# A change to a kernel

A Trainium2 kernel in raw Bass. Each change is traced through the code before it is run; then its result is given, and at the end why.

## The inputs

From the reference program:

~~~python
D_MODEL = 1024
BATCH = 1
SEQ = 1024
DEPTH = 1
DEC_BATCH = 8
DEC_SEQ = 1
PAST_LEN = 4096
PAGE_SIZE = 128
RET_HEADS = 4
RET_DK = 128
RET_DV = 256
FOX_HEADS = 8
FOX_HD = 64
RET_QK_W = RET_HEADS * RET_DK
RET_V_W = RET_HEADS * RET_DV
FOX_W = FOX_HEADS * FOX_HD
D_FF = 2816
CONV_W = 3
CHUNK = 128
Q_BLOCK = 128
ROPE_BASE = 10000.0
LN_EPS = 1e-5
GN_EPS = 1e-5
ALPHA = (2 * DEPTH) ** 0.25
BETA = (8 * DEPTH) ** -0.25
IN_SPLITS = (RET_QK_W, RET_QK_W, RET_V_W, RET_V_W, FOX_W, FOX_W, FOX_W, FOX_HEADS, D_MODEL, D_MODEL)
IN_COLS = sum(IN_SPLITS)
kernel_name = 'hybrid_retention_fox_convffn_step'
~~~

The reference program's inputs, by name, type and shape:

~~~text
x_prompt: float32 [1, 1024, 1024]
x_sample: float32 [8, 1, 1024]
cache_k: float32 [1, 320, 128, 8, 64]
cache_v: float32 [1, 320, 128, 8, 64]
cache_logf: float32 [1, 320, 128, 8]
state_ret: float32 [1, 8, 4, 128, 256]
state_conv: float32 [1, 8, 2, 2816]
page_table: int32 [8, 32]
w_in: float32 [1, 1024, 6664]
b_f: float32 [1, 8]
ret_gn_w: float32 [1, 1024]
ret_gn_b: float32 [1, 1024]
w_pa: float32 [1, 1024, 1024]
w_pb: float32 [1, 512, 1024]
w_o: float32 [1, 1024, 1024]
ln1_w: float32 [1, 1024]
ln1_b: float32 [1, 1024]
w_up: float32 [1, 1024, 2816]
w_gate: float32 [1, 1024, 2816]
conv_w: float32 [1, 3, 2816]
conv_b: float32 [1, 2816]
w_down: float32 [1, 2816, 1024]
ln2_w: float32 [1, 1024]
ln2_b: float32 [1, 1024]
~~~

## The kernel

This version passes the check below. Parts that the changes do not touch are left out, as marked.

~~~python
from contextlib import ExitStack
import numpy as np
import concourse.bass as bass
from concourse import mybir
F32 = mybir.dt.float32
F32R = mybir.dt.float32r
BF16 = mybir.dt.bfloat16
I32 = mybir.dt.int32
ACT = mybir.ActivationFunctionType
ALU = mybir.AluOpType
AX = mybir.AxisListType
P = 128
D = 1024
SEQ = 1024
NS = 8
T = SEQ + NS
KD = D // P
NCH = 3
TC = T // NCH
RH, DK, DV = 4, 128, 256
FH, HD = 8, 64
NPG, PG = 32, 128
# ... lines 23 to 28 left out
QB = SEQ // P
C_RQ, C_RK, C_RV, C_RG = 0, 512, 1024, 2048
C_FQ, C_FK, C_FV, C_FF, C_GA, C_GB = 3072, 3584, 4096, 4608, 4616, 5640
RING = 2
ds = bass.ds
def chunk(n):
    return slice(n * TC, (n + 1) * TC)
# ... lines 36 to 48 left out
def job(base, parity, local):
    return base + local, (parity + local) % RING
def load_weight(g, eng, jb, src, kt=KD, m=P):
    j, slot = jb
    wait_apart(eng, g.w_split, j + 1, g.mm_chunk)
    eng.dma_start(g.w_raw[slot][:, 0:kt, 0:m], src).then_inc(g.w_land[slot], 16)
def split_hi(g, act, jb, kt=KD, m=P):
    j, slot = jb
    act.wait_ge(g.w_land[slot], (j - slot) * (16 // RING) + 16)
    act.wait_ge(g.mm_chunk, NCH * (j + 1))
    act.activation(g.w_hi[slot][:, 0:kt, 0:m], g.w_raw[slot][:, 0:kt, 0:m], ACT.Copy).then_inc(g.w_rounded, 1)
def split_lo(g, dve, jb, kt=KD, m=P):
    j, slot = jb
    dve.wait_ge(g.w_rounded, j + 1)
    dve.tensor_tensor(g.w_lo[slot][:, 0:kt, 0:m], g.w_raw[slot][:, 0:kt, 0:m],
                      g.w_hi[slot][:, 0:kt, 0:m].bitcast(F32), ALU.subtract).then_inc(g.w_split, 1)
def product(g, pe, jb, xh, xl, kt=KD, m=P, before=None, ready=None, after=None):
    j, slot = jb
    pe.wait_ge(g.w_split, RING + j + 1)
    for n in range(NCH):
        pe.wait_ge(g.bank_free[n], j + 1)
        if before:
            before(n)
        for k in range(kt):
            if ready and n == 0:
                ready(k)
            for i, (w, x) in enumerate(((g.w_hi, xh), (g.w_hi, xl), (g.w_lo, xh))):
                mm = pe.matmul(g.bank[n][0:m, 0:TC], w[slot][:, k, 0:m], x[:, k, chunk(n)],
                               start=(k == 0 and i == 0), stop=(k == kt - 1 and i == 2))
# ... lines 78 to 83 stand in the diff
    bf16 = bf16 or mybir.dt.np(BF16)
    f = np.float32
    c = {}
    i = np.arange(P)
    c["ident"] = np.eye(P, dtype=f)
# ... lines 89 to 97 left out
    lg = np.log(1.0 - 2.0 ** (-5.0 - np.arange(RH, dtype=np.float64)))
    rel = i[None, :] - i[:, None]
    intra = np.where(rel[:, None, :] >= 0, np.exp(lg[None, :, None] * np.maximum(rel, 0)[:, None, :]), 0.0)
    hc = np.zeros((RH, P, 2 * P + 4))
# ... lines 102 to 115 left out
def prepare(nc, g, a, c, o):
    with ExitStack() as ctx:
        sb = lambda n, s, d=F32: ctx.enter_context(nc.sbuf_tensor(n, s, d))
        sem = lambda n: ctx.enter_context(nc.semaphore(n))
# ... lines 120 to 139 left out
        bank = g.bank
        sums = [*bank[0:NCH], bank[4]]
        x_in = a["x_prompt"].rearrange("a (t p) d -> (a t) p d", p=P)
        with nc.Block() as block:
            @block.sync
            def _(sp):
                sp.dma_start(g.ident[:], c["ident"]).then_inc(const_land, 16)
                with sp.Fori(0, QB // STAGES) as it:
                    for u in range(STAGES):
                        sp.wait_ge(x_turned, it * (2 * STAGES) + 2 * u + 2)
                        sp.dma_start(stage[u][:], x_in[ds(it * STAGES + u, 1)].rearrange("a p d -> (a p) d")).then_inc(x_land[u], 16)
# ... lines 151 to 161 left out
            def _(pe):
                pe.nop().then_inc(x_turned, 2 * STAGES)
                pe.nop().then_inc(g.mm_chunk, NCH * RING)
                pe.wait_ge(const_land, 16)
                def turn(q, u, rows_n):
                    for half in range(2):
                        pe.wait_ge(x_split, q * 2 + half + 1)
                        for k in range(4):
                            mm = pe.transpose(bank[2 * (u % 2) + half][:, k * P:k * P + rows_n],
                                              stage[u][0:rows_n, (4 * half + k) * P:(4 * half + k + 1) * P],
                                              g.ident[0:rows_n, 0:rows_n])
                        mm.then_inc(x_turned, 1)
# ... lines 174 to 179 left out
                for n in range(4):
# ... lines 181 to 183 left out
                    for h in range(4):
                        mm = pe.transpose(bank[4 + n][:, h * P:(h + 1) * P], view[:, 4 * hg + h, :], g.ident[:])
                    mm.then_inc(rows_turned, 1)
# ... lines 187 to 189 left out
                for f in range(FT):
                    mm = pe.transpose(bank[3][:, f * 20:(f + 1) * 20], conv_rows[:, f * P:(f + 1) * P], g.ident[0:20, 0:20])
                mm.then_inc(conv_turned, 1)
                pe.wait_ge(const_land, 64)
                for n in range(4):
# ... lines 195 to 199 left out
                    for h in range(4):
                        pe.matmul(sums[n][:, h * P:(h + 1) * P], later_row[:], row_t[:, s, 4 * hg + h, :], start=True, stop=False)
                        mm = pe.matmul(sums[n][:, h * P:(h + 1) * P], total_b[s][:, 4 * hg + h, :], later_page[:], start=False, stop=True)
# ... lines 203 to 280 left out
def fox(nc, g, a, c, o):
    with ExitStack() as ctx:
        sb = lambda n, s, d=F32: ctx.enter_context(nc.sbuf_tensor(n, s, d))
        sem = lambda n: ctx.enter_context(nc.semaphore(n))
# ... lines 285 to 298 left out
        bank = g.bank
# ... lines 300 to 318 left out
        with nc.Block() as block:
# ... lines 320 to 345 left out
            def _(pe):
                with pe.Fori(0, NIT) as it:
                    for u in range(2):
# ... lines 349 to 354 left out
                        for t in range(QB + 1):
# ... lines 356 to 360 left out
                            mm = pe.transpose(b[0:n, P:2 * P], vT[:, t * P:t * P + n], g.ident[:])
                            if t == QB:
                                mm = pe.transpose(b[0:n, 2 * P:3 * P], q_new_t[:], g.ident[:])
# ... lines 364 to 368 left out
                        def qk(s):
                            i, r = s // 2, s % 2
                            pe.wait_ge(expd, pair * STEPS + s + 1)
                            for piece in range(0, i + 1, 4):
# ... lines 373 to 377 left out
                                mm = pe.matmul(out[:, 0:n * P], q2[:, r, i * P:(i + 1) * P], k2[:, r, piece * P:(piece + n) * P],
                                               start=False, stop=not last, skip_group_check=True)
                                if last:
                                    mm = pe.matmul(out[:, (n - 1) * P:n * P], ident_b[:], causal[:],
                                                   start=False, stop=True, skip_group_check=True)
                            mm.then_inc(logits, 1)
                        def turn_prob(s):
                            i = s // 2
                            pe.wait_ge(expd, pair * STEPS + s + 3)
                            for part in range(1 if i < 4 else 2):
                                done = pair * STEPS + s if part == 0 else pair * len(LONG) + LONG.index(s)
                                pe.wait_ge(pt_out[part], done + 1)
                                for n, blk in enumerate(range(4 * part, min(i + 1, 4 * part + 4))):
                                    mm = pe.transpose(bank[part][:, n * P:(n + 1) * P], prob[s % 2][:, blk * P:(blk + 1) * P], g.ident[:])
                                mm.then_inc(pt[part], 1)
                        def values(s):
# ... lines 394 to 398 left out
                            for blk in range(i + 1):
                                mm = pe.matmul(bank[2][:, 0:HD], prob_t[s % 2][:, blk, :], kv[u][:, blk, 1, r * HD:(r + 1) * HD],
# ... lines 401 to 419 left out
                for t in range(QB + 1):
                    n = P if t < QB else NS
                    mm = pe.transpose(bank[3][0:n, t * FH:(t + 1) * FH], g.lf[:, t * P:t * P + n], g.ident[0:FH, 0:FH])
                mm.then_inc(lf_turned, 1)
            @block.scalar
            def _(act):
# ... lines 426 to 428 left out
                with act.Fori(0, NIT) as it:
                    for u in range(2):
                        pair = it * 2 + u
                        j0 = it * 6 + 1 + 3 * u
# ... lines 433 to 448 left out
                        for t in range(QB + 1):
# ... lines 450 to 452 left out
                            if t == QB:
                                act.activation(g.knew[:, ds(pair * P, P)], b[0:NS, 0:P], ACT.Copy)
                                act.activation(g.vnew[:, ds(pair * P, P)], b[0:NS, P:2 * P], ACT.Copy)
                                act.activation(g.qnew[:, ds(pair * P, P)], b[0:NS, 2 * P:3 * P], ACT.Copy).then_inc(turned_out, 1)
                            else:
                                act.activation(kv[u][:, t, :, :], b[:, 0:2 * P].rearrange("p (w e) -> p w e", w=2), ACT.Copy).then_inc(turned_out, 1)
# ... lines 459 to 468 left out
                        for s in range(STEPS):
                            if s + 1 < STEPS:
                                softmax(s + 1)
                            if s in LONG:
                                n = s // 2 + 1 - 4
                                act.wait_ge(pt[1], pair * len(LONG) + LONG.index(s) + 1)
                                act.activation(prob_t[s % 2][:, 4:4 + n, :], bank[1][:, 0:n * P].rearrange("p (b t) -> p b t", t=P), ACT.Copy).then_inc(pt_out[1], 1)
# ... lines 476 to 483 left out
            def _(dve):
# ... lines 485 to 501 left out
                with dve.Fori(0, NIT) as it:
                    for u in range(2):
                        pair = it * 2 + u
                        j0 = it * 6 + 1 + 3 * u
                        for w in range(3):
# ... lines 507 to 514 left out
                            for n in range(NCH):
# ... lines 516 to 525 left out
                                ins.then_inc(g.bank_free[n], 1)
                        for n in range(NCH):
                            chunk_ready(g, dve, j0 + 2, n)
                            dve.tensor_copy(vT[:, chunk(n)], bank[n][:, 0:TC]).then_inc(g.bank_free[n], 1)
# ... lines 530 to 551 left out
def fo_copy(g, act, pair, i, fo_turned, fo_out, fo_stored, foT):
    if i == 0:
        act.wait_ge(fo_stored, pair * 16)
    act.wait_ge(fo_turned, pair * QB + i + 1)
    act.activation(foT[:, i * P:(i + 1) * P], g.bank[7][:, 0:P], ACT.Copy).then_inc(fo_out, 1)
# ... lines 557 to 566 stand in the diff
    return range(sum(counts[:e]), sum(counts[:e + 1]))
def share(total, parts, e):
    return range(total * e // parts, total * (e + 1) // parts)
def retain(nc, g, a, c, o):
    with ExitStack() as ctx:
        sb = lambda n, s, d=F32: ctx.enter_context(nc.sbuf_tensor(n, s, d))
        sem = lambda n: ctx.enter_context(nc.semaphore(n))
# ... lines 574 to 587 left out
        cos, sin = sb("cos", [P, T]), sb("sin", [P, T])
        hc = sb("head_const", [P, 2 * P + 4])
        gn = sb("group_norm_cols", [P, 2, 2])
        rqT, rkT = sb("rq_t", [P, T]), sb("rk_t", [P, T])
        rvT = sb("rv_t", [P, 2, T])
        t1, t2 = sb("rot_cos", [P, TC]), sb("rot_sin", [P, TC])
        krows = sb("rk_rows", [P, QB + 1, P])
        vrows = sb("rv_rows", [P, QB + 1, DV])
# ... lines 596 to 603 left out
        sg = [t1, t2]
        bank = g.bank
# ... lines 606 to 610 left out
            sem(n) for n in ("dec_shifted", "dec_prob", "dec_summed", "dec_pv", "dec_normed", "dec_turned", "dec_fos_out", "dec_fos_stored"))
        inv_ready, setup, new_stored, pages_land = sem("dec_inv_ready"), sem("ret_setup"), sem("new_stored"), sem("pages_land")
        rot_part, rot = sem("rot_part"), sem("rot")
        rows_t, rows_out = sem("rows_turned"), sem("rows_out")
        qd_done, ik, ik_out, st_new = sem("qd_done"), sem("ik"), sem("inner_out"), sem("state_new")
# ... lines 616 to 629 stand in the diff
            with eng.Fori(0, RH - 1) as h:
                body(h, False)
            body(RH - 1, True)
        with nc.Block() as block:
            @block.sync
            def _(sp):
# ... lines 636 to 643 left out
                def load_q(n, u):
                    sp.dma_start(qb[u][:], g.q_dram[ds(n, 1), :].to_broadcast([P, FH * HD])).then_inc(qb_land[u], 16)
                def page_ids(n, q):
                    at = ds(n * NPG + q * (SLOTS * GRP), SLOTS * GRP)
                    return nc.values_load_multi_w_load_instructions(pages[0:1, at], [mybir.EngineType.SP],
                                                                    min_val=0, max_val=POOL - 1)[1]
                def load_group(ring, land, used, cache, n, q, slot, ids):
                    sp.wait_ge(used, n * NG + q * SLOTS + slot + 1)
                    for p in range(GRP):
                        page = cache[ds(ids[slot * GRP + p], 1)].rearrange("n r h e -> (n r) (h e)")
                        sp.dma_start(ring[slot][:, p, :], page).then_inc(land[slot], 16)
# ... lines 655 to 657 left out
                with sp.Fori(0, NG // SLOTS) as q:
                    ids = page_ids(0, q)
                    for slot in range(SLOTS):
                        load_group(keys, k_land, k_used, ck, 0, q, slot, ids)
                def period(n):
                    with sp.Fori(0, NG // SLOTS) as q:
                        key_ids, value_ids = page_ids(n + 1, q), page_ids(n, q)
                        for slot in range(SLOTS):
                            load_group(keys, k_land, k_used, ck, n + 1, q, slot, key_ids)
                            load_group(vals, v_land, v_used, cv, n, q, slot, value_ids)
                with sp.Fori(0, RH - 1) as h:
# ... lines 669 to 683 left out
                for j in range(FH // 2):
                    sp.dma_start(g.fo_dram[j, :, SEQ:T], fos[:, j, :]).then_inc(fos_stored, 16)
                sp.wait_ge(fos_stored, 16 * (FH // 2))
            @block.gpsimd
            def _(pool):
                def all_max(n):
                    wait_apart(pool, maxed, n + 1, g.mm_chunk)
# ... lines 691 to 697 left out
                def body(h, last):
                    pool.wait_ge(gated, h * 6)
                    pool.dma_start(hc[:], c["head_const"][ds(h, 1)].rearrange("a p c -> (a p) c")).then_inc(hc_land, 16)
# ... lines 701 to 706 left out
                    pool.dma_start(st_s[:], a["state_ret"].rearrange("a b h d e -> d (a h) b e")[:, ds(h, 1)].rearrange("d a b e -> d (a b) e")).then_inc(s_land, 16)
                    pool.wait_ge(hc_land, h * 48 + 48)
                    pool.wait_ge(rot, h * 6 + 3)
# ... lines 710 to 719 left out
                    if not last:
                        for j in range(NJ + 1, NJ + 6):
# ... lines 722 to 725 left out
            def _(pe):
                def cache_values(n, u, i, first):
                    slot = i % SLOTS
# ... lines 729 to 731 left out
                    pe.wait_ge(v_land[slot], n * (NG // SLOTS * GRP * 16) + (i // SLOTS + 1) * GRP * 16)
                    for p in range(GRP):
                        for j in range(4):
                            mm = pe.matmul(bank[7][32 * j:32 * j + 2, 0:P], score[u][:, i * GRP + p, 2 * j:2 * j + 2],
                                           vals[slot][:, p, j * P:(j + 1) * P], start=(first and p == 0), stop=False)
                    mm.then_inc(v_used, 1)
                def cache_tail(n, u):
# ... lines 739 to 742 left out
                    for j in range(4):
                        mm = pe.matmul(bank[7][32 * j:32 * j + 2, P:P + 1], psum_p[u][:, 2 * j:2 * j + 2],
                                       ones_col[:], start=True, stop=True)
                    mm.then_inc(pv, 1)
# ... lines 747 to 750 left out
                for w in range(4):
                    product(g, pe, job(J0, 1, w), g.xh, g.xl)
                pe.wait_ge(setup, 1)
                def body(h, last):
                    def values_a(e):
                        for i in take(VALUES_A, e):
                            cache_values(h * 2, 0, i, i == 0)
                    def values_b(e):
                        for i in take(VALUES_B_LAST if last else VALUES_B, e):
                            cache_values(h * 2 + 1, 1, i, i == 0)
                    def ending(n):
                        if n == 0:
# ... lines 763 to 784 stand in the diff
                        pe.wait_ge(ik_out, h * QB + t + 1)
                        if t >= 1:
                            pe.wait_ge(st_new, h * QB + t)
                        if t >= 2:
                            pe.wait_ge(o_out, h * NB + t - 1)
                        mm = pe.matmul(b[:, 0:DV], inner[:, t, :], vrows[:, t, :], start=True, stop=(t == 0))
                        if t:
                            mm = pe.matmul(b[:, 0:DV], qd[:, t, :], state[t % 3][:], start=False, stop=True)
                        mm.then_inc(o_mm, 1)
                    for t in range(QB):
                        pe.wait_ge(rows_out, h * NB + max(t + 1, NB if t == 0 else 0))
                        if t >= 2:
                            pe.wait_ge(ik_out, h * QB + t - 1)
                            pe.wait_ge(st_new, h * QB + t - 1)
# ... lines 799 to 804 stand in the diff
                            values_a(15 + t)
                        if t == QB - 2:
# ... lines 807 to 818 stand in the diff
                        pe.wait_ge(s_new, h * NS + b_ + 1)
# ... lines 820 to 829 stand in the diff
                        for e in range(2):
# ... lines 831 to 842 stand in the diff
            @block.scalar
            def _(act):
# ... lines 845 to 881 stand in the diff
                        act.wait_ge(rows_t, h * NB + t + 1)
                        if t < QB:
                            act.activation(krows[:, t, :], b[:, 0:P], ACT.Copy, scale=hc[:, KDEC])
# ... lines 885 to 902 stand in the diff
                        n = P if t < QB else NS
                        b = bank[3] if t % 2 == 0 else bank[6]
                        act.wait_ge(rn_t, h * NB + t + 1)
# ... lines 906 to 931 stand in the diff
            def _(dve):
                def cache_logits(n, u, i):
                    if i < NG:
                        slot = i % SLOTS
                        if i == 0:
                            dve.wait_ge(qb_land[u], wide_count(n, u))
                        dve.wait_ge(k_land[slot], n * (NG // SLOTS * GRP * 16) + (i // SLOTS + 1) * GRP * 16)
                        dve.tensor_tensor(keys[slot][:], keys[slot][:], qb[u][:].unsqueeze(1).to_broadcast([P, GRP, FH * HD]), ALU.mult).then_inc(k_mult, 1)
                    if i >= 1:
                        slot = (i - 1) % SLOTS
                        dve.wait_ge(k_mult, n * NG + i)
                        dve.tensor_reduce(score[u][:, (i - 1) * GRP:i * GRP, :],
                                          keys[slot][:].rearrange("p g (h e) -> p g h e", e=HD), AX.X, ALU.add).then_inc(k_used, 1)
                def wide_count(n, u):
                    return (n - u) * 8 + 16
                def cache_max(n, u):
# ... lines 948 to 953 left out
                    dve.tensor_tensor(score[u][:], score[u][:], g.dec_bias[:, ds(n, 1)].rearrange("p a s h -> p (a s) h"), ALU.add).then_inc(biased, 1)
# ... lines 955 to 967 left out
                def cache_out(n):
                    dve.wait_ge(turned, n + 1)
                    for r in range(2):
                        rows = slice(r * HD, (r + 1) * HD)
                        ins = dve.tensor_copy(fos[rows, :, ds(n, 1)].rearrange("p j n -> p (j n)"),
# ... lines 973 to 975 left out
                split_lo(g, dve, job(J0, 1, 1))
# ... lines 977 to 987 left out
                def rotate(j, r0, w, n):
                    dst, scale, k, b = (rqT, rkT)[w], (1.0, DK ** -0.5)[w], 3 * w + n, bank[n]
                    chunk_ready(g, dve, j, n)
                    dve.wait_ge(rot, r0 + k)
                    dve.scalar_tensor_tensor(t1[:], b[:, 0:TC], scale, cos[:, chunk(n)], ALU.mult, ALU.mult).then_inc(rot_part, 1)
                    for r in range(2):
                        src, out = slice((1 - r) * 64, (2 - r) * 64), slice(r * 64, (r + 1) * 64)
                        ins = dve.scalar_tensor_tensor(t2[out, :], b[src, 0:TC], scale, sin[src, chunk(n)], ALU.mult, ALU.mult)
                    ins.then_inc(g.bank_free[n], 1)
                    dve.wait_ge(g.bank_free[n], j + 2)
                    dve.tensor_tensor(dst[:, chunk(n)], t1[:], t2[:], ALU.add).then_inc(rot, 1)
                for w in range(3):
                    if w:
                        split_lo(g, dve, job(J0, 1, w + 1))
                    for n in range(NCH):
                        if w < 2:
                            rotate(J0 + w, 0, w, n)
                        for i in share(NG, 9, 3 * w + n):
                            cache_logits(0, 0, i)
                cache_max(0, 0)
                split_lo(g, dve, job(J0, 1, 4))
                cache_shift(0, 0)
                def body(h, last):
                    def keys_a(e):
                        for i in take(KEYS_A, e):
                            cache_logits(h * 2 + 1, 1, i)
                    def keys_b(e):
                        if not last:
# ... lines 1016 to 1029 stand in the diff
                        dve.tensor_tensor(inner[:, t, :], b[:, 0:P], hc[:, IN], ALU.mult).then_inc(ik_out, 1)
                        if t == 0:
                            dve.wait_ge(fin_stored, h * 16)
                            dve.tensor_copy(state[1][:], b[:, P:P + DV]).then_inc(st_new, 1)
                        else:
                            dve.wait_ge(st_new, h * QB + t)
                            if t >= 2:
                                dve.wait_ge(o_mm, h * NB + t - 1)
# ... lines 1038 to 1044 stand in the diff
                    cache_out(h * 2)
                    dve.wait_ge(o_mm, h * NB + QB)
                    dve.tensor_tensor(kmask, krows[0:NS, QB, :].unsqueeze(1).to_broadcast([NS, NS, DK]),
                                      own[:].unsqueeze(2).to_broadcast([NS, NS, DK]), ALU.mult).then_inc(masks, 1)
                    dve.tensor_tensor(qmask[:], rqT[:, SEQ:T].unsqueeze(1).to_broadcast([P, NS, NS]), own_col[:], ALU.mult).then_inc(masks, 1)
                    dve.wait_ge(s_land, h * 16 + 16)
                    for b_ in range(NS):
                        dve.wait_ge(kv_s, h * NS + b_ + 1)
                        dve.scalar_tensor_tensor(st_s[:, b_, :], st_s[:, b_, :], hc[:, RDEC], bank[4 + b_ % 2][:, 0:DV], ALU.mult, ALU.add).then_inc(s_new, 1)
                    nxt(8)
                    keys_b(0)
                    for t in range(NB):
                        n = P if t < QB else NS
                        dve.wait_ge(o_out, h * NB + t + 1)
                        dve.wait_ge(mean, h * NB + t)
                        dve.bn_stats(stats[0:n, :], vrows[0:n, t, :]).then_inc(stat, 1)
                        wait_apart(dve, stat, h * NB + t + 1, g.mm_chunk)
# ... lines 1062 to 1064 left out
                    dve.wait_ge(mean, (h + 1) * NB)
                    dve.tensor_scalar(mv[:, :, 1], mv[:, :, 1], EPS, None, ALU.add).then_inc(rstd_part, 1)
                    dve.wait_ge(rstd_part, h * 2 + 2)
                    dve.reciprocal(rstd[:], rstd[:]).then_inc(rstd_done, 1)
                    dve.wait_ge(rstd_done, h + 1)
                    for t in range(NB):
# ... lines 1071 to 1080 stand in the diff
                            dve.wait_ge(rn_out, (h + 1) * 2 * NB)
                            dve.tensor_tensor(rvT[:, w - 8, chunk(n)], rvT[:, w - 8, chunk(n)], sg[k % 2][:], ALU.mult).then_inc(gated, 1)
                            keys_b(6 + k)
                    if not last:
                        for w in range(2):
                            nxt(NJ + w)
                            for n in range(NCH):
                                rotate(h * NJ + (J0 + NJ + w), h * 6 + 6, w, n)
                                keys_b(12 + 3 * w + n)
                        nxt(NJ + 2)
# ... lines 1091 to 1093 left out
                        nxt(NJ + 3)
# ... lines 1095 to 1101 left out
def tile_of(w, f, k0=0, kt=KD):
    return w.rearrange("a (k p) c -> p (a k) c", p=P)[:, k0:k0 + kt, ds(f * P, P)]
def finish(nc, g, a, c, o):
    JA = 13 + 10 * RH
    JB = JA + KD
    JO = JB + KD
    JF = JO + KD
    NT = QB + 1
    assert (NT + 2) * D <= 2 * KD * T
# ... lines 1111 to 1113 left out
    sections, f0, j0 = [], 0, JF
    for n in (8, 7, 7):
        sections.append((f0, n, j0, j0 + 2 * n))
        f0, j0 = f0 + n, j0 + 2 * n + KD
    JEND = j0
    assert f0 == FT
    with ExitStack() as ctx:
        sb = lambda n, s, d=F32: ctx.enter_context(nc.sbuf_tensor(n, s, d))
        sem = lambda n: ctx.enter_context(nc.semaphore(n))
        at = nc.sbuf_base
        acc = sb("acc", [P, KD, T])
        mh = nc.alloc_sbuf_tensor_at("merged_hi", [P, KD, T], F32R, offset=at)
        at = nc.sbuf_base
# ... lines 1127 to 1143 left out
        bank = g.bank
# ... lines 1145 to 1157 left out
        with nc.Block() as block:
            @block.sync
            def _(sp):
                def load_gate(i):
                    if i >= 2:
                        for n in range(NCH):
                            sp.wait_ge(g.bank_free[n], JA + i)
                    sp.dma_start(gate[i % 2][:], g.gate_dram[i]).then_inc(gate_land[i % 2], 16)
                def load_raw(n):
                    if n >= LANDS:
                        sp.wait_ge(s_hi, n - LANDS + 1)
                    sp.dma_start(raw[n], g.g_dram[n] if n < KD else g.fo_dram[n - KD]).then_inc(s_land[n % LANDS], 16)
# ... lines 1170 to 1173 left out
                sp.wait_ge(g.mm_chunk, NCH * (RING + JB))
# ... lines 1175 to 1181 left out
                with sp.Fori(0, FT) as f:
                    sp.wait_ge(cr_out, f + 1)
                    sp.dma_start(o[10].rearrange("a b w f -> (a b w) f")[:, ds(f * P, P)], cr[0:2]).then_inc(cr_stored, 16)
                    sp.dma_start(o[11].rearrange("a b w f -> (a b) w f")[:, 1, ds(f * P, P)], cr[2:2 + NS]).then_inc(cr_stored, 16)
# ... lines 1186 to 1229 left out
            def _(pe):
# ... lines 1231 to 1269 left out
                for t in range(NT):
# ... lines 1271 to 1273 left out
                    for k in range(KD):
                        mm = pe.transpose(g.pair[t % 2][0:n, k * P:(k + 1) * P], acc[:, k, t * P:t * P + n], g.ident[:])
# ... lines 1276 to 1518 left out
def build_program(nc, a, c, o):
    with ExitStack() as ctx:
        sb = lambda n, s, d=F32: ctx.enter_context(nc.sbuf_tensor(n, s, d))
        sem = lambda n: ctx.enter_context(nc.semaphore(n))
# ... lines 1523 to 1525 left out
        g.bank = ([ps(f"bank{n}", 512) for n in range(NCH)]
                  + [g.pair[i // 2][:, 512 * (i % 2):512 * (i % 2) + 512] for i in range(4)] + [ps("bank7", 512)])
        g.ident = sb("ident", [P, P])
        g.x_at = nc.sbuf_base
        g.xh, g.xl = sb("x_hi", [P, KD, T], F32R), sb("x_lo", [P, KD, T], F32R)
        g.conv_cols, g.eps = sb("conv_cols", [P, FT, 20]), sb("eps", [P, 1])
        g.w_raw = [sb(f"w_raw{i}", [P, KD, P]) for i in range(RING)]
        g.w_hi = [sb(f"w_hi{i}", [P, KD, P], F32R) for i in range(RING)]
        g.w_lo = [sb(f"w_lo{i}", [P, KD, P], F32R) for i in range(RING)]
        g.w_land = [sem(f"w_land{i}") for i in range(RING)]
        g.w_rounded, g.w_split, g.mm_chunk = sem("w_rounded"), sem("w_split"), sem("mm_chunk")
        g.bank_free = [sem(f"bank_free{n}") for n in range(NCH)]
# ... lines 1538 to 1543 left out
        g.gate_dram = nc.dram_tensor("gate_t_scratch", [2 * KD, P, T], F32).ap()
        g.g_dram = nc.dram_tensor("gated_t_scratch", [KD, P, T], F32).ap()
        g.dec_bias = attention_part.enter_context(nc.sbuf_tensor("dec_bias", [P, NS, NPG + 1, FH], F32))
        fox_part = ExitStack()
        g.lf = fox_part.enter_context(nc.sbuf_tensor("logf", [FH, T], F32))
# ... lines 1549 to 1578 left out
~~~

## The check

Each version is built for the chip and then run in the instruction-level simulator with its race detector on. The run must end, and the outputs must be finite and agree with the reference within bounds. A version can fail by a data race, a semaphore race, a deadlock, NaN or inf, wrong values, a read of memory that it has not written, or a refusal by the build. The simulator fills memory that was never written with NaN and refuses most reads of bytes that still belong to an earlier tile.

## Change 1, to the kernel above

~~~diff
--- before.py
+++ after.py
@@ -78,6 +78,18 @@
         mm.then_inc(g.mm_chunk, 1)
         if after:
             after(n)
+def product_part(g, pe, jb, xh, xl, i, kt=KD, m=P):
+    j, slot = jb
+    n, k = i // kt, i % kt
+    if i == 0:
+        pe.wait_ge(g.w_split, RING + j + 1)
+    if k == 0:
+        pe.wait_ge(g.bank_free[n], j + 1)
+    for q, (w, x) in enumerate(((g.w_hi, xh), (g.w_hi, xl), (g.w_lo, xh))):
+        mm = pe.matmul(g.bank[n][0:m, 0:TC], w[slot][:, k, 0:m], x[:, k, chunk(n)],
+                       start=(k == 0 and q == 0), stop=(k == kt - 1 and q == 2))
+    if k == kt - 1:
+        mm.then_inc(g.mm_chunk, 1)
 def chunk_ready(g, eng, j, n):
     eng.wait_ge(g.mm_chunk, NCH * (RING + j) + n + 1)
 def constants(bf16=None):
@@ -557,10 +569,11 @@
 GRP = 2
 NG = NPG // GRP
 SLOTS = 4
-VALUES_A = (1,) * 12 + (1,) * 3 + (1,) + (0,) * 6
-KEYS_A = (1,) * 12 + (1,) * 3 + (1,) + (0,) * 6
-VALUES_B = (0, 1) + (1,) * 3 + (0,) * 3 + (1,) * 12
-VALUES_B_LAST = (2,) * 8 + (0,) * 12
+PARTS = NCH * KD
+VALUES_A = (1, 2, 1, 1, 2, 1) + (0, 1, 1, 0, 1, 1, 0, 1, 1) + (1, 0, 1, 0, 0, 0, 0)
+KEYS_A = (1, 2, 1, 1, 2, 1) + (0, 1, 1, 0, 1, 1, 0, 1, 1) + (1, 0, 1, 0, 0, 0, 0)
+VALUES_B = (1, 1, 1, 1) + (0, 0, 0) + (1,) + (1,) * 7 + (2, 2)
+VALUES_B_LAST = (2,) * 8 + (0,) * 9
 KEYS_B = (1,) + (0, 1, 0, 0) + (0,) + (1,) * 6 + (1,) * 6 + (1, 1, 0)
 assert all(sum(s) == NG for s in (VALUES_A, KEYS_A, VALUES_B, VALUES_B_LAST, KEYS_B))
 def take(counts, e):
@@ -616,14 +629,13 @@
         o_mm, o_out, stat, mean, rstd_part, rstd_done, gnd = (sem(n) for n in ("ret_o", "ret_o_out", "gn_stat", "gn_mean", "rstd_part", "rstd_done", "gn_done"))
         rn_t, rn_out = sem("rn_turned"), sem("rn_out")
         gate_stored = [sem("gate_stored0"), sem("gate_stored1")]
-        gate_rows = vrows[:].rearrange("p t e -> p (t e)")
         gated, g_stored, st_stored, fin_stored = sem("gated"), sem("g_stored"), sem("st_stored"), sem("fin_stored")
         masks, s_land, kv_s, s_new = sem("own_masks"), sem("s_land"), sem("kv_sample"), sem("s_new")
         J0 = 13
         NJ = 10
         IN, QDEC = slice(0, P), slice(P, 2 * P)
         KDEC, CDEC, RDEC = (slice(2 * P + i, 2 * P + i + 1) for i in range(3))
-        COLS = (C_RQ, C_RK, C_GA, C_GA + P, C_GB, C_GB + P, C_RV, C_RV + P, C_RG, C_RG + P)
+        COLS = (C_RQ, C_RK, C_GA, C_GA + P, C_RV, C_RV + P, C_GB, C_GB + P, C_RG, C_RG + P)
         STEP = (DK, DK) + (DV,) * 8
         NB = QB + 1
         def heads(eng, body):
@@ -763,22 +775,28 @@
                             cache_tail(h * 2 + 1, 1)
                         elif n == 2:
                             cache_turn(h * 2 + 1)
-                    for w in (4, 5, 6, 7):
+                    def parts(w, of):
+                        for i in of:
+                            product_part(g, pe, job(h * NJ + J0, 1, w), g.xh, g.xl, i)
+                    for w in (4, 5):
                         product(g, pe, job(h * NJ + J0, 1, w), g.xh, g.xl, after=lambda n, w=w: values_a(3 * (w - 4) + n))
+                    parts(6, share(PARTS, NB, 0))
                     for n in range(NCH):
-                        pe.wait_ge(g.bank_free[n], h * NJ + J0 + 9)
+                        pe.wait_ge(g.bank_free[n], h * NJ + J0 + 7)
                     pe.wait_ge(rot, h * 6 + 6)
                     for t in range(NB):
                         n = P if t < QB else NS
                         b = bank[3] if t % 2 == 0 else bank[6]
+                        if t:
+                            parts(6, share(PARTS, NB, t))
                         if t >= 2:
                             pe.wait_ge(rows_out, h * NB + t - 1)
                         pe.transpose(b[0:n, 0:P], rkT[:, t * P:t * P + n], g.ident[:])
                         for e in range(2):
                             mm = pe.transpose(b[0:n, (1 + e) * P:(2 + e) * P], rvT[:, e, t * P:t * P + n], g.ident[:])
                         mm.then_inc(rows_t, 1)
-                        if t % 3 == 2:
-                            values_a(12 + t // 3)
+                        values_a(6 + t)
+                    parts(7, range(3))
                     pe.wait_ge(qd_done, h + 1)
                     def out(t):
                         b = bank[3] if t % 2 == 0 else bank[6]
@@ -799,6 +817,8 @@
                         b = bank[4 + t % 2]
                         pe.matmul(b[:, 0:P], rkT[:, t * P:(t + 1) * P], rqT[:, t * P:(t + 1) * P], start=True, stop=True)
                         pe.matmul(b[:, P:P + DV], krows[:, t, :], vrows[:, t, :], start=True, stop=True).then_inc(ik, 1)
+                        if t < QB - 1:
+                            parts(7, range(3 * t + 3, 3 * t + 6))
                         if t >= 1:
                             out(t - 1)
                         if t < QB - 1:
@@ -807,12 +827,14 @@
                             cache_tail(h * 2, 0)
                     out(QB - 1)
                     cache_turn(h * 2)
+                    parts(8, range(4))
                     pe.wait_ge(masks, h * 2 + 2)
                     pe.wait_ge(st_new, (h + 1) * QB)
                     for b_ in range(NS):
                         if b_ >= 2:
                             pe.wait_ge(s_new, h * NS + b_ - 1)
                         pe.matmul(bank[4 + b_ % 2][:, 0:DV], kmask[:, b_, :], vrows[0:NS, QB, :], start=True, stop=True).then_inc(kv_s, 1)
+                        parts(8, (4 + b_,))
                     values_b(0)
                     pe.wait_ge(o_out, h * NB + QB)
                     for b_ in range(NS):
@@ -820,10 +842,15 @@
                         mm = pe.matmul(bank[3][0:NS, 0:DV], qmask[:, b_, :], st_s[:, b_, :], start=(b_ == 0), stop=(b_ == NS - 1))
                     mm.then_inc(o_mm, 1)
                     values_b(1)
-                    product(g, pe, job(h * NJ + J0, 1, 8), g.xh, g.xl, after=lambda n: values_b(2 + n))
+                    parts(8, range(12, PARTS))
+                    values_b(2)
+                    parts(9, range(8))
+                    values_b(3)
                     for t in range(NB):
                         n = P if t < QB else NS
                         b = bank[3] if t % 2 == 0 else bank[6]
+                        if t < 8:
+                            parts(9, (8 + t,))
                         pe.wait_ge(gnd, h * NB + t + 1)
                         if t >= 2:
                             wait_apart(pe, rn_out, h * 2 * NB + 2 * t - 2, g.w_split)
@@ -831,12 +858,15 @@
                             mm = pe.transpose(b[:, e * P:e * P + n], vrows[0:n, t, e * P:(e + 1) * P], g.ident[0:n, 0:n])
                         mm.then_inc(rn_t, 1)
                         if t % 3 == 2:
-                            values_b(5 + t // 3)
+                            values_b(4 + t // 3)
+                    parts(9, range(16, PARTS))
+                    values_b(7)
                     if last:
-                        product(g, pe, job(h * NJ + J0, 1, 9), g.xh, g.xl, after=ending)
+                        for n in range(NCH):
+                            ending(n)
                     else:
-                        for w in range(9, NJ + 3):
-                            product(g, pe, job(h * NJ + J0, 1, w), g.xh, g.xl, after=lambda n, w=w: values_b(8 + 3 * (w - 9) + n))
+                        for w in range(NJ, NJ + 3):
+                            product(g, pe, job(h * NJ + J0, 1, w), g.xh, g.xl, after=lambda n, w=w: values_b(8 + 3 * (w - NJ) + n))
                         product(g, pe, job(h * NJ + J0, 1, NJ + 3), g.xh, g.xl, after=ending)
                     pe.wait_ge(rn_out, (h + 1) * 2 * NB)
                 heads(pe, body)
@@ -845,37 +875,42 @@
                 def cache_exp(n, u):
                     act.wait_ge(shifted, n + 1)
                     act.activation(score[u][:], score[u][:], ACT.Exp).then_inc(prob, 1)
-                def gate_of(j, j0, q, tile, b):
-                    split_hi(g, act, job(j0, 1, j + 1))
-                    at = b * T
-                    act.wait_ge(gate_stored[b], q)
-                    for n in range(NCH):
-                        chunk_ready(g, act, j0 + j, n)
-                        act.activation(gate_rows[:, at + n * TC:at + (n + 1) * TC], bank[n][:, 0:TC], ACT.Sigmoid).then_inc(g.bank_free[n], 1)
-                    for n in range(NCH):
-                        act.wait_ge(g.bank_free[n], j0 + (j + 2))
-                    act.dma_start(g.gate_dram[ds(tile, 1)].rearrange("a p t -> (a p) t"), gate_rows[:, at:at + T]).then_inc(gate_stored[b], 16)
+                def gate_chunk(j, i, h, tile, n):
+                    b = i % 2
+                    act.wait_ge(gate_stored[b], h * 96 + (16 * (i // 2) + 1))
+                    chunk_ready(g, act, j, n)
+                    act.activation(sg[b][:], bank[n][:, 0:TC], ACT.Sigmoid).then_inc(g.bank_free[n], 1)
+                    act.wait_ge(g.bank_free[n], j + 2)
+                    act.dma_start(g.gate_dram[ds(tile, 1), :, chunk(n)].rearrange("a p t -> (a p) t"), sg[b][:]).then_inc(gate_stored[b], 16)
                 for b in range(2):
                     act.nop().then_inc(gate_stored[b], 1)
                 split_hi(g, act, job(J0, 1, 1))
                 split_hi(g, act, job(J0, 1, 2))
+                act.wait_ge(rot, 6)
                 for b in range(2):
-                    gate_of(2 + b, J0, 1, b, b)
+                    split_hi(g, act, job(J0, 1, 3 + b))
+                    for n in range(NCH):
+                        gate_chunk(J0 + 2 + b, 3 * b + n, 0, b, n)
                 cache_exp(0, 0)
                 def body(h, last):
                     nxt = lambda w: split_hi(g, act, job(h * NJ + J0, 1, w + 1))
-                    for b in range(2):
-                        gate_of(4 + b, h * NJ + J0, h * 32 + 17, h * 2 + (KD + b), b)
-                    for w in (6, 7):
+                    def silu(k):
+                        w, n = 8 + k // NCH, k % NCH
+                        chunk_ready(g, act, h * NJ + (J0 + w), n)
+                        act.wait_ge(gated, h * 6 + max(0, k - 1))
+                        act.activation(sg[k % 2][:], bank[n][:, 0:TC], ACT.Silu).then_inc(g.bank_free[n], 1)
+                    def store_gated(e):
+                        act.wait_ge(gated, h * 6 + 3 * (e + 1))
+                        act.dma_start(g.g_dram[ds(h * 2 + e, 1)].rearrange("a p t -> (a p) t"), rvT[:, e, :]).then_inc(g_stored, 16)
+                    for w in (4, 5):
                         nxt(w)
                         for n in range(NCH):
                             chunk_ready(g, act, h * NJ + J0 + w, n)
-                            if w == 6 and n == 0:
+                            if w == 4 and n == 0:
                                 act.wait_ge(g_stored, h * 32)
-                            act.activation(rvT[:, w - 6, chunk(n)], bank[n][:, 0:TC], ACT.Copy).then_inc(g.bank_free[n], 1)
+                            act.activation(rvT[:, w - 4, chunk(n)], bank[n][:, 0:TC], ACT.Copy).then_inc(g.bank_free[n], 1)
+                    nxt(6)
                     act.wait_ge(hc_land, h * 48 + 48)
-                    for b in range(2):
-                        act.wait_ge(gate_stored[b], h * 32 + 33)
                     for t in range(NB):
                         n = P if t < QB else NS
                         b = bank[3] if t % 2 == 0 else bank[6]
@@ -885,18 +920,28 @@
                         else:
                             act.activation(krows[0:n, t, :], b[0:n, 0:P], ACT.Copy)
                         act.activation(vrows[0:n, t, :], b[0:n, P:P + DV], ACT.Copy).then_inc(rows_out, 1)
+                        if t % 3 == 2:
+                            gate_chunk(h * NJ + (J0 + 6), 6 + t // 3, h, h * 2 + KD, t // 3)
+                    nxt(7)
                     for t in range(NB):
                         n = P if t < QB else NS
                         b = bank[3] if t % 2 == 0 else bank[6]
                         act.wait_ge(o_mm, h * NB + t + 1)
                         act.activation(vrows[0:n, t, :], b[0:n, 0:DV], ACT.Copy).then_inc(o_out, 1)
+                        if t in (1, 4, 6):
+                            gate_chunk(h * NJ + (J0 + 7), 9 + (1, 4, 6).index(t), h, h * 2 + (KD + 1), (1, 4, 6).index(t))
                         if t == QB - 1:
                             cache_exp(h * 2 + 1, 1)
                             nxt(8)
+                            for b_ in range(2):
+                                act.wait_ge(gate_stored[b_], h * 96 + 97)
+                            silu(0)
                     act.wait_ge(st_new, (h + 1) * QB)
                     act.dma_start(o[8].rearrange("a b h d e -> (a b h) d e")[ds(h, 1)].rearrange("a d e -> (a d) e"), state[QB % 3][:]).then_inc(fin_stored, 16)
                     act.wait_ge(s_new, (h + 1) * NS)
                     act.dma_start(o[9].rearrange("a b h d e -> d (a h) b e")[:, ds(h, 1)].rearrange("d a b e -> d (a b) e"), st_s[:]).then_inc(st_stored, 16)
+                    silu(1)
+                    nxt(9)
                     act.wait_ge(rstd_part, h * 2 + 1)
                     act.activation(rstd[:], mv[:, :, 1], ACT.Sqrt).then_inc(rstd_part, 1)
                     for t in range(NB):
@@ -906,26 +951,25 @@
                         for e in range(2):
                             act.activation(rvT[:, e, t * P:t * P + n], b[:, e * P:e * P + n], ACT.Identity,
                                            scale=gn[:, 0, e:e + 1], bias=gn[:, 1, e:e + 1]).then_inc(rn_out, 1)
-                    for w in (8, 9):
-                        if w == 9:
-                            nxt(9)
-                        for n in range(NCH):
-                            k = 3 * (w - 8) + n
-                            chunk_ready(g, act, h * NJ + J0 + w, n)
-                            act.wait_ge(gated, h * 6 + max(0, k - 1))
-                            act.activation(sg[k % 2][:], bank[n][:, 0:TC], ACT.Silu).then_inc(g.bank_free[n], 1)
-                        act.wait_ge(gated, h * 6 + 3 * (w - 7))
-                        act.dma_start(g.g_dram[ds(h * 2 + (w - 8), 1)].rearrange("a p t -> (a p) t"), rvT[:, w - 8, :]).then_inc(g_stored, 16)
+                    silu(2)
+                    silu(3)
+                    store_gated(0)
+                    silu(4)
+                    silu(5)
+                    store_gated(1)
                     if not last:
                         nxt(NJ)
                         nxt(NJ + 1)
+                        act.wait_ge(rot, h * 6 + 12)
                         for b in range(2):
-                            gate_of(NJ + 2 + b, h * NJ + J0, h * 32 + 33, h * 2 + (2 + b), b)
+                            nxt(NJ + 2 + b)
+                            for n in range(NCH):
+                                gate_chunk(h * NJ + (J0 + NJ + 2 + b), 12 + 3 * b + n, h, h * 2 + (2 + b), n)
                         cache_exp(h * 2 + 2, 0)
                 heads(act, body)
                 act.wait_ge(g_stored, RH * 32)
                 for b in range(2):
-                    act.wait_ge(gate_stored[b], RH * 32 + 1)
+                    act.wait_ge(gate_stored[b], RH * 96 + 1)
                 act.wait_ge(st_stored, RH * 16)
                 act.wait_ge(fin_stored, RH * 16)
             @block.vector
@@ -1016,14 +1060,16 @@
                             for i in take(KEYS_B, e):
                                 cache_logits(h * 2 + 2, 0, i)
                     nxt = lambda w: split_lo(g, dve, job(h * NJ + J0, 1, w + 1))
-                    for w in (4, 5, 6, 7):
+                    for w in (4, 5):
                         nxt(w)
                         for n in range(NCH):
                             keys_a(3 * (w - 4) + n)
                             if w == 4 and n == 0:
                                 cache_sum(h * 2, 0)
-                    for e in range(12, 15):
-                        keys_a(e)
+                    nxt(6)
+                    for t in range(NB):
+                        keys_a(6 + t)
+                    nxt(7)
                     for t in range(QB):
                         b = bank[4 + t % 2]
                         dve.wait_ge(ik, h * QB + t + 1)
@@ -1038,7 +1084,7 @@
                             dve.scalar_tensor_tensor(state[(t + 1) % 3][:], state[t % 3][:], hc[:, CDEC], b[:, P:P + DV], ALU.mult, ALU.add).then_inc(st_new, 1)
                         if t < QB - 1:
                             keys_a(15 + t)
-                        if t == 3:
+                        if t == 4:
                             cache_max(h * 2 + 1, 1)
                     cache_norm(h * 2)
                     cache_shift(h * 2 + 1, 1)
@@ -1071,10 +1117,9 @@
                         n = P if t < QB else NS
                         dve.tensor_scalar(vrows[0:n, t, :], vrows[0:n, t, :], mv[0:n, t, 0:1], rstd[0:n, t:t + 1], ALU.subtract, ALU.mult).then_inc(gnd, 1)
                     cache_sum(h * 2 + 1, 1)
+                    nxt(9)
                     keys_b(5)
                     for w in (8, 9):
-                        if w == 9:
-                            nxt(9)
                         for n in range(NCH):
                             k = 3 * (w - 8) + n
                             dve.wait_ge(g.bank_free[n], h * NJ + J0 + w + 2)
~~~

### Trace

1. The hunks in order.
- New `product_part`: one (chunk, k) slice of a product; banks 0-2, `w_split`, `bank_free`, `mm_chunk`.
- Tables: `PARTS` = 24; `VALUES_A`, `KEYS_A`, `VALUES_B` redistributed; `VALUES_B_LAST` shortened by three zeros.
- `gate_rows` (alias of `vrows`) dropped. `COLS` reordered, so jobs 4,5 are RV and 6,7 are GB.
- PE: jobs 6,7,8,9 are cut into parts among transposes (banks 3,6), inner products (4,5), sample updates and norm transposes.
- ACT: `gate_of` becomes `gate_chunk` through `sg` = `t1`,`t2`, with new `gate_stored` counts. `silu(0)`, `silu(1)` and `nxt(9)` move earlier.
- DVE: `nxt(6)`, `nxt(7)` and `nxt(9)` moved; `keys_a` events renumbered; `cache_max` at t=4.

2. Table sums and lengths. `VALUES_A`: 8+6+2=16, with 22 entries. Events used are 0-5, 6-14 and 15-21, all 22. `VALUES_B`: 4+0+1+7+4=16, with 17 entries. Events are 0-3, 4-6, 7 and 8+3*(w-10)+n = 8..16. The last head uses only 0..7, which is 2*8=16. Every group is visited once.

3. `COLS` against consumers. Entries 4..9 all step by DV, so a swap leaves `STEP` valid. Jobs 4,5 go to `rvT[:, w - 4]`; job 6 goes to tile `h * 2 + KD`, job 7 to `h*2+KD+1`; jobs 12,13 (the next head's GA) go to `h*2+2+b`. The data land where the old version put them.

4. Do the parts of job 6 match their reader? `share(24, 9, t)` has bounds 0,2,5,8,10,13,16,18,21,24. Chunk 0 ends at i=7 in t=2, chunk 1 at i=15 in t=5, chunk 2 at i=23 in t=8. ACT calls `gate_chunk` at t=2,5,8 after that t's transpose, and PE issues the parts before that transpose. `bank_free[n] >= J+7` (J = h*NJ+J0) is job 5 evacuated (after job j the count is j+2), so both `rvT` and the bank are ready. No cycle.

5. Job 7: parts 0-2, then `3*t+3..3*t+5`. Chunk 0 ends at t=1, chunk 1 at t=4, chunk 2 at t=6. Its bank waits, J+8, are met by the job 6 gates. ACT takes the chunks after `o_out` for t=1,4,6. `o_mm` for t=1 is produced by `out(1)` at PE t=2, after the chunk-0 part; t=4 and t=6 are alike. The parts' accumulation groups are interleaved with others only across different banks; per the Trainium skill's PSUM page, `first_mm` clears only its own bank and the quadrants written, so the chains in banks 0-2 survive the starts in 3-7.

6. Job 8: parts 0-3, then 4..11 with `b_`, then 12..23. ACT's `silu(0)` stands inside the t=7 trip, before `o_out` for t=8. Can it block PE? It needs chunk 0, i=7, issued at `b_`=3. PE reaches that after `masks`, `st_new` and `s_new`; those are DVE work needing `o_mm` up to QB, `cache_out` and `kv_s`. None needs the ninth `o_out`. `cache_exp` just before needs `cache_shift`, which DVE issues before the masks. PE's next wait is `o_out` h*NB+8, incremented before `silu(0)`. It closes.

7. Job 9: parts 0-7 need `bank_free[0]` J+10, from `silu(0)`, and `w_split` from DVE `nxt(8)`, after `s_new`. Parts 8-15 in the norm loop need `silu(1)`, placed before ACT's `nxt(9)`. Parts 16-23 need `silu(2)`, which waits for `gated` h*6+1. DVE's first gate multiply waits for all `rn_out`, whose transposes PE issued before part 16. DVE's `nxt(9)` before it needs only job 8 complete, whose parts PE issued earlier, plus the load of job 10. That load's exact position is left out, but its printed condition is the split of job 8, given by `nxt(7)`. No cycle is visible.

8. Weight ring. ACT splits: `nxt(4)`,`nxt(5)`,`nxt(6)`,`nxt(7)`,`nxt(8)`,`nxt(9)`, each once; DVE has the same sequence. `split_hi` of job j waits for `3*(j+1)`, which is job j-2 complete. For `nxt(7)` (job 8) ACT is past the last job 6 gate. At the tail, `nxt(10..13)` gives jobs 11..14, and 14 is the next head's job 4. In the prologue jobs 3 and 4 are split after `rot` 6, while rotations need only jobs 1 and 2. Good.

9. `gate_stored` counts. The nop gives 1. Prologue i=0..5: three DMAs per parity, 49. Body i=6..11: 97. i=12..17: 145 = 96+49. The wait `h*96+16*(i//2)+1` gives 1,17,33,49,65,81,97,113,129, exactly the earlier DMAs complete. End: 3*96+97=385=4*96+1. One DMA per semaphore is in flight, which meets the rule of the skill's DMA page that only the full 16 means all data landed.

10. Does `sg` collide with the rotation scratch? Prologue gates wait `rot` 6; tail gates wait `h*6+12`; both are after the last reads of `t1`,`t2`. `silu(0)` and `silu(1)` follow the wait 97 on both parities. `silu(k)` waits `gated` k-1, the DVE read of the same buffer at k-2. The next rotation writes `t1` after DVE has observed silus that follow those DMAs. Each DMA reads `sg` after `bank_free[n] >= j+2`, the activation's own completion. Ordered.

11. Is the removed guard on `vrows` missed? Its DMA source is gone; the remaining readers (norm transposes) are covered by ACT's `rn_t` waits. `rvT` reuse keeps `g_stored` at w=4.

12. The SP order couples the rings: value i is loaded behind key i of the next sample, which needs group i-4 reduced, made by `cache_logits(i-3)`. A side: value 7 (e5) needs call 4 at e3; value 13 (e14) needs call 10 at e9; value 15 needs 12. DVE reaches these without that PE event. B side: value 3 needs no new reduction; value 4 (e7) needs call 1 in the stats loop; value 5 (e8) needs call 2 at k=0; value 8 (e11) needs call 5 at k=3; value 10 (e13) needs 7 at k=5; value 13 (e15) needs 10 at event 14; value 15 needs 12 at event 16. Reverse: key i needs value i-5 used. Key 9 (event 13) needs value 4 (e7); key 13 (event 17) needs value 8 (e11), before the job 11 chunk 1. Both directions close.

13. `values_b(0)` now takes group 0 in ordinary heads, right after `cache_turn`. Its waits at i=0 are left out, but `VALUES_B_LAST` took groups at event 0 in the same place, with the same `cache_values`. Score 1 is next overwritten after jobs 2 and 3 of the next head, past `ending(0)`. In the last head, `ending` runs without a product; its tail and turn depend on DVE work whose PE inputs, all parts of job 9, are already issued.

14. Weighing. No fault was met. The riskiest new access is the gate and SiLU traffic in `t1`/`t2`, closed by `act.wait_ge(gate_stored[b_], h * 96 + 97)` and the `rot` and `gated` waits. The remaining risk sits in the unseen Pool load order and cache helpers. The forecast is that this version passes.

Verdict before the run: it passes the check (chance of passing: 82 in 100).

### Result

The version passed the check. It also gave the right result on a Trainium2 chip.

## Why change 1 passed

A near version deadlocked:

~~~text
DeadlockException: Deadlock detected!
simulate(): machine quiescent with 48 timeline(s) still parked — deadlock:
  core 0 I-13476: parked on SemWait { wait: SyncWait { sync_type: semaphore, id: 164, ant_name: Some("k_used"), wait_mode: sem_ge_reg, wait_value: None, wait_reg: Some("SP_tmp_4108") }, receive_overhead_ns: 0 }
  core 0 I-13556: parked on SemWait { wait: SyncWait { sync_type: semaphore, id: 103, ant_name: Some("w_split"), wait_mode: sem_ge_reg, wait_value: None, wait_reg: Some("Pool_tmp_4761") }, receive_overhead_ns: 8 }
[cut]
~~~

From that version to this one:

~~~diff
--- before.py
+++ after.py
@@ -573,5 +573,5 @@
 VALUES_A = (1, 2, 1, 1, 2, 1) + (0, 1, 1, 0, 1, 1, 0, 1, 1) + (1, 0, 1, 0, 0, 0, 0)
 KEYS_A = (1, 2, 1, 1, 2, 1) + (0, 1, 1, 0, 1, 1, 0, 1, 1) + (1, 0, 1, 0, 0, 0, 0)
-VALUES_B = (1,) * 16 + (0,)
+VALUES_B = (1, 1, 1, 1) + (0, 0, 0) + (1,) + (1,) * 7 + (2, 2)
 VALUES_B_LAST = (2,) * 8 + (0,) * 9
 KEYS_B = (1,) + (0, 1, 0, 0) + (0,) + (1,) * 6 + (1,) * 6 + (1, 1, 0)
~~~

The easiest place to break is the coupling between the two cache rings on the SP queue. `period` loads a key group of the next sample, then the value group of the same index. Key load i waits on `k_used` for group i-4, which call i-3 of `cache_logits` reduces. By `KEYS_B`, call 1 falls at event 2 and call 2 only at event 6, `keys_b(6 + k)` with k=0. That call stands behind `dve.wait_ge(rn_out, (h + 1) * 2 * NB)`, so it needs all nine norm transposes of PE.

The near version's `(1,) * 16 + (0,)` consumed value groups 4, 5 and 6 at events 4, 5 and 6, inside that transpose loop (t = 2, 5, 8). At t=5 PE waits for value 5, behind key 5, behind call 2, behind the transposes t=6 to 8 that PE has not issued. The message shows SP parked on `k_used`, as this cycle requires. The Pool wait on `w_split` is likely a weight load held up by it. The pairing is likely, since the message is cut.

`VALUES_B = (1, 1, 1, 1) + (0, 0, 0) + (1,) + (1,) * 7 + (2, 2)` takes nothing at events 4 to 6. Value 4 comes at event 7, after the loop, and value 5 at event 8. The deciding rule is in the code: a queue runs in order and its waits block what follows.

The trace in hindsight. The forecast was right. Step 12 decided it: it derives the key and value coupling and gives value 5 (e8) call 2 at k=0, though it never says that the zeros at events 4 to 6 keep the wait out of the transpose loop. Step 14 ranks the `t1`/`t2` traffic as riskiest instead.

False: step 12, "call 10 at e9"; `KEYS_A` has 0 at e9, and call 10 is at e10. Step 8, "rotations need only jobs 1 and 2"; `rotate(J0 + w` uses jobs 0 and 1. Step 6, "PE's next wait is o_out"; `s_new` waits and `values_b(0)` come first. Step 13, "right after `cache_turn`"; parts 0-3 of job 8, the `masks` and `st_new` waits and the whole `b_` loop stand between `cache_turn(h * 2)` and `values_b(0)`.

Steps 7, 13 and 14 leaned on left-out lines of the Pool loads and cache helpers; the run met no deadlock there.

To carry over. When work is redistributed over event tables whose loads share one in-order queue, check for each consumed group which call on the other engine frees the load ahead of it, and whether that call waits for work the consumer issues later.
